# A change to a kernel

A Trainium2 kernel in raw Bass. Each change is traced through the code before it is run; then its result is given, and at the end why.

## The inputs

From the reference program:

~~~python
D_MODEL = 1024
BATCH = 1
SEQ = 512
DEPTH = 2
HEAD_DIM = 64
ROPE_THETA = 10000.0
Q_BLOCK = 128
A_HEADS = 8
A_KV_HEADS = 2
A_WINDOW = 128
B_HEADS = 4
IDX_HEADS = 4
IDX_DIM = 64
IDX_TOPK_MAX = 256
IDX_W_SCALE = (IDX_HEADS * IDX_DIM) ** -0.5
C_HEADS = 4
C_NOPE = 64
C_ROPE = 32
C_V = 64
C_Q_RANK = 256
C_KV_RANK = 128
A_Q = A_HEADS * HEAD_DIM
A_KV = A_KV_HEADS * HEAD_DIM
B_Q = B_HEADS * HEAD_DIM
B_KV = HEAD_DIM
IDX_Q = IDX_HEADS * IDX_DIM
IN_SPLITS = (A_Q, A_KV, A_KV, B_Q, B_KV, B_KV, IDX_Q, IDX_DIM, IDX_HEADS, C_Q_RANK, C_KV_RANK, C_ROPE)
IN_COLS = A_Q + 2 * A_KV + B_Q + 2 * B_KV + IDX_Q + IDX_DIM + IDX_HEADS + C_Q_RANK + C_KV_RANK + C_ROPE
MIX_WIDTH = A_HEADS * HEAD_DIM + B_HEADS * HEAD_DIM + C_HEADS * C_V
N_EXPERTS = 16
N_GROUPS = 4
EXPERTS_PER_GROUP = N_EXPERTS // N_GROUPS
TOP_K = 2
D_EXPERT = 256
DEEPNORM_ALPHA = (2 * DEPTH) ** 0.25
DEEPNORM_BETA = (8 * DEPTH) ** -0.25
LN_EPS = 1e-5
RMS_EPS = 1e-6
N_A_LAYERS = DEPTH // 2
def setup_inputs(seed=0):
    out = dict(first_inputs(seed))
    for name, value in second_inputs(seed + 1).items():
        if name != "x":
            out[name + "_2"] = value
    return out
def setup_inputs(seed=0):
    import zlib
    import numpy as np
    out = dict(_drawn_inputs(seed))
    spreads = {}
    factors = {'attn_sinks': 6.903, 'c_q_norm_g': 8.0, 'c_kv_norm_g': 8.0}
    for name, (base, spread) in spreads.items():
        noise = np.random.default_rng([zlib.crc32(name.encode()), seed]).standard_normal(out[name].shape)
        drawn = base * np.exp(spread * noise) if base else spread * noise
        out[name] = __import__('jax').numpy.asarray(drawn.astype(out[name].dtype))
    for name, factor in factors.items():
        out[name] = (out[name] * factor).astype(out[name].dtype)
    return out
~~~

## The kernel

This version passes the check below. Parts that the changes do not touch are left out, as marked.

~~~python
from contextlib import ExitStack
import numpy as np
import concourse.bass as bass
from concourse import mybir
F32, F32R, I32 = mybir.dt.float32, mybir.dt.float32r, mybir.dt.int32
ALU = mybir.AluOpType
ACT = mybir.ActivationFunctionType
AX = mybir.AxisListType
P, T, D, L = 128, 512, 1024, 2
KD = D // P
NT = T // P
HD = 64
# ... lines 13 to 18 left out
GK = 11
MASKED = -1.0e30
# ... lines 21 to 24 left out
UNITS = 64
# ... lines 26 to 41 left out
def build_program(nc, a, out):
    keys_dram = [nc.dram_tensor(f"keys_scratch_{n}", (P, KD * T), F32R, kind="Internal").ap() for n in ("hi", "lo")]
    with ExitStack() as ctx:
        cursor = [(nc.sbuf_base + 63) // 64 * 64]
        def sb(name, shape, dt=F32):
            size = int(np.prod(shape[1:])) * 4
            t = nc.alloc_sbuf_tensor_at(name, shape, dt, offset=cursor[0])
            cursor[0] += (size + 31) // 32 * 32
            assert cursor[0] <= nc.sbuf_usable_end, name
            return t
# ... lines 52 to 66 left out
        at_sums = cursor[0]
# ... lines 68 to 70 left out
        at_tmp = cursor[0]
        tmp = sb("tmp", [P, 2, T])
        at_rot = cursor[0]
        rot = sb("rotated", [P, 2, T])
        ident, ones = sb("ident", [P, P]), sb("ones", [P, 1])
# ... lines 76 to 78 left out
        col = sb("attn_cols", [P, 4, 8])
# ... lines 80 to 123 left out
        def over(t, name, shape, dt=F32, at=0):
            cursor[0] = t + at
            return sb(name, shape, dt)
# ... lines 127 to 136 left out
        m_hi = [over(at_w_hi, f"moe_hi{i}", [P, M_SLOT], F32R, 4096 * i) for i in range(3)] + \
               [over(at_xs_hi, f"moe_hi{i}", [P, M_SLOT], F32R, 4096 * (i - 3)) for i in range(3, 6)]
        m_lo = [over(at_w_lo, f"moe_lo{i}", [P, M_SLOT], F32R, 4096 * i) for i in range(3)] + \
               [over(at_xs_lo, f"moe_lo{i}", [P, M_SLOT], F32R, 4096 * (i - 3)) for i in range(3, 6)]
        xt_hi, xt_lo = over(at_xs_hi, "x_rows_hi", [P, NT, D], F32R), over(at_xs_lo, "x_rows_lo", [P, NT, D], F32R)
        ht_hi, ht_lo = over(at_xs_hi, "h_turned_hi", [P, 2, 256], F32R, 12288), over(at_xs_lo, "h_turned_lo", [P, 2, 256], F32R, 12288)
        gt2 = over(at_sums, "gates_by_slot", [E, SLOTS])
        gates_t = over(at_rstd, "logits", [E, T])
        slot_row = over(at_rstd, "slot_row", [P, T])
        h_slot, sg_slot = over(at_tmp, "h_slot", [P, 2, 256]), over(at_rot, "silu_slot", [P, 2, 256])
# ... lines 147 to 149 left out
        po_hi, po_lo = sb("pooled_hi", [P, KD, T], F32R), sb("pooled_lo", [P, KD, T], F32R)
        cursor[0] = region0
        dtab = sb("d_tab", [P, 2, T])
# ... lines 153 to 165 stand in the diff
        AHEAD = [[F_SIZE[FIRST[q][0]] for q in range(4)], [W_FULL] * 4]
        ps = ctx.enter_context(nc.psum_tensor("ps", [P, 8, T], F32))
        STAT, RB, MB, CENTRE = 2, 3, 4, 0
        sem = lambda name: ctx.enter_context(nc.semaphore(name))
# ... lines 170 to 190 left out
        s_full, masked, p_exp, p_norm = sem("s_full"), sem("masked"), sem("p_exp"), sem("p_norm")
        pt_full, pt_copied = sem("pt_full"), sem("pt_copied")
        o_full, o_hi_done, o_split = sem("o_full"), sem("o_hi_done"), sem("o_split")
# ... lines 194 to 234 left out
        def batches():
            for qt in range(NT):
                k0 = max(qt - 1, 0)
                yield dict(sinks=True, tiles=slice(0, 4), at=qt * P, units=[
                    dict(q=heads[64 * h:64 * h + 64, t, qt * P:qt * P + P],
                         keys=[(heads[64 * h:64 * h + 64, 4, k0 * P:qt * P + P], 0)],
                         W=(qt - k0 + 1) * P, mask=mask_a[:, (0 if qt else P):2 * P], scale=0.125,
                         sink=4 * h + t, col=4 * h + t, o=P * t + 64 * h,
                         v=[va[:, b, 64 * h:64 * h + 64] for b in range(k0, qt + 1)]) for t in range(4) for h in range(2)])
            for qt in range(NT):
                yield dict(sinks=False, tiles=slice(6, 8), at=qt * P, units=[
                    dict(q=qc[0:96, h, qt * P:qt * P + P], keys=[(kc[0:96, h, 0:qt * P + P], 0)],
                         W=(qt + 1) * P, mask=mask_c[:, (3 - qt) * P:T], scale=96 ** -0.5, sink=None, col=h, o=64 * h,
                         v=[vc[:, b, 64 * h:64 * h + 64] for b in range(qt + 1)]) for h in range(4)])
            for qt in range(NT):
                yield dict(sinks=False, tiles=slice(4, 6), at=qt * P, units=[
                    dict(q=heads[64 * (h % 2):64 * (h % 2) + 64, 5 + h // 2, qt * P:qt * P + P],
                         keys=[(heads[64 * (h % 2):64 * (h % 2) + 64, 7, 0:qt * P + P], 0)],
# ... lines 253 to 262 stand in the diff
                               v=[dv[:, b, 3 * P * e + g * P + 64 * h:3 * P * e + g * P + 64 * h + 64]
                                  for b, g in ((0, 0), (1, 0), (2, 0), (3, 0), (c, 1), (c, 2))],
                               row=64 * h, at=c * P)
# ... lines 266 to 272 left out
            return (tmp, rot)[m // 2 % 2][:, m % 2, :]
        BA, UD = list(batches()), [list(units_d(e)) for e in range(2)]
        UN = [dict(un, B=B, last=i == len(ba["units"]) - 1) for B, ba in enumerate(BA) for i, un in enumerate(ba["units"])]
# ... lines 276 to 282 stand in the diff
            eng.wait_ge(sem_, value)
            eng.sem_inc(waited, 1)
        block = ctx.enter_context(nc.Block())
        @block.sync
        def _(sp):
            def load(jp, s, n, src):
                sp.wait_ge(w_split, 2 * jp + s + 1)
                sp.dma_start(stage[:, s, 0:n], src).then_inc(w_landed[s], 16)
            for s in range(2):
                half = slice(s * KD // 2, (s + 1) * KD // 2)
# ... lines 293 to 295 left out
            for dst, src in ((flat(tabs), a["tab"]), (tabc[:, :], a["tabc"]),
                             (mask_a[:, :], a["mask_a"]), (mask_c[:, :], a["mask_c"]), (tri[:, :], a["tri"]),
                             (ident[:, :], a["ident"]), (wr[:, :], a["w_router"]),
                             (rbias[:, :].rearrange("p (a n) -> p a n", a=1), a["rbias"].partition_broadcast(P)), (flat(ngain), a["ngain"])):
                sp.dma_start(dst, src).then_inc(const_landed, 16)
            for l in range(L):
                j = l * JL
                def first_weights(i):
                    kind, n = FIRST[i]
                    src = {"head": lambda: one(a["w_in"], l * 15 + 4 + n), "c": lambda: one(a["w_in"], l * 15 + n),
# ... lines 306 to 311 left out
                sp.dma_start(nsink[:, :].rearrange("p (a n) -> p a n", a=1), a["nsink"][bass.ds(l, 1), :].partition_broadcast(P)).then_inc(layer_landed, 16)
# ... lines 313 to 328 left out
                def gate_up_weights(st, i):
                    if st > 0:
                        sp.wait_ge(gu_lo, l * 4 * STEPS + 4 * (st - 1) + 2 * i + 2)
                    src = a["w_gu"][bass.ds(group_of(st // 4) * 16 + (l * 64 + st % 4 * 4), 4), :, 512 * i:512 * i + 512]
                    sp.dma_start(gu_stage[i][:, :, :], src.rearrange("c p n -> p c n")).then_inc(gu_landed[i], 16)
                def down_weights(st, i):
                    if st > 0:
                        sp.wait_ge((dn_lo, dn_lo_pool)[i], l * STEPS + st)
                    src = a["w_dn"][bass.ds(group_of(st // 4) * 8 + (l * 32 + 4 * i), 4), :, 256 * (st % 4):256 * (st % 4) + 256]
                    sp.dma_start(staged(4 + i), src.rearrange("c p n -> p c n")).then_inc(dn_landed[i], 16)
# ... lines 339 to 397 left out
        def _(pool):
# ... lines 399 to 444 left out
            for i, ms in enumerate(KEY_TILES):
                hold(pool, hk_split, ms[-1] + 1)
                for half, ahead, d in ((hs_hi, w2_hi, keys_dram[0]), (hs_lo, w2_lo, keys_dram[1])):
                    src = flat(ahead)[:, 0:3 * T] if i == 0 else flat(half)[:, (GK - KD + ms[0]) * T:(GK - KD + ms[-1] + 1) * T]
# ... lines 449 to 461 left out
        def _(pe):
# ... lines 463 to 580 left out
            def scores(un, n, banks):
                b = banks[n % len(banks)]
                q = un["q"] if isinstance(un["q"], list) else [un["q"]]
                for i, (k, at) in enumerate(un["keys"]):
                    w = k.shape[-1]
                    last = pe.matmul(ps[:, b + at // T, at % T:at % T + w], q[i], k, start=True, stop=True)
                last.then_inc(s_full, 1)
            def transposes(un, n, probs, bank, ring):
                for i in range(un["W"] // P):
                    last = pe.transpose(ps[:, bank + i // 4, (i % 4) * P:(i % 4) * P + P], probs[:, n % ring, i * P:i * P + P],
                                        ident[:, :])
                last.then_inc(pt_full, 1)
            def attend(l):
                c0, N = l * UNITS, len(UN)
                def mix(n):
                    un = UN[n]
                    ba, nb = BA[un["B"]], un["W"] // P
                    if un is UN[0] or UN[n - 1]["last"]:
                        if un["B"] >= 2:
                            pe.wait_ge(rows_ready, l * BATCHES + un["B"] - 1)
                    pe.wait_ge(pt_copied, c0 + n + 1)
# ... lines 602 to 604 left out
                    last.then_inc(o_full, 1)
# ... lines 606 to 614 left out
                for n in range(3):
                    scores(UN[n], n, S_BANKS)
                keep_clock(4, 4)
                for n in range(N + 5):
                    if n < N:
                        if n > 0 and BA[UN[n]["B"]]["sinks"]:
                            keep_clock(1, 4 + n % 2, 1)
                        pe.wait_ge(p_exp, c0 + n + 1)
                        transposes(UN[n], n, prob, 4 + n % 2, S_RING)
                    if n + 3 < N:
                        pe.wait_ge(masked, c0 + n + 1)
                        scores(UN[n + 3], n + 3, S_BANKS)
                    if 0 <= n - 1 < N:
                        mix(n - 1)
# ... lines 629 to 652 stand in the diff
                pe.wait_ge(dc_made, l + 1)
                pe.wait_ge(group_ready, l + 1)
                gh = pairs[:, 0, 64:84]
# ... lines 656 to 661 left out
                for k in range(4, KD):
                    for t in range(NT):
                        last = pe.transpose(ps[:, 4 + t, (k % 4) * P:(k % 4) * P + P], x[:, k, t * P:t * P + P], ident[:, :])
# ... lines 665 to 757 left out
            for l in range(L):
# ... lines 759 to 776 left out
                for i in range(2 if l == 0 else 4, 17):
                    late = {2: 2, 3: 2}.get(i // 2, 0) if l > 0 else 0
                    job(j + i // 2, i % 2, c + i // 2 - late, i % 2, xs_hi, xs_lo, M={"kr": 64, "vb": 68}.get(FIRST[i][0], P),
                        bank=FOUR_BANKS[i] if l > 0 and i < 6 else None)
# ... lines 781 to 913 left out
            def dilated():
                j, c = JS["dilated"], AS["dilated"]
                def two_pairs(p2):
                    n_rope, n_unit, n_v = L * N_ROPE + p2 * 12, L * UNITS + p2 * 16, p2 * 6
# ... lines 918 to 924 stand in the diff
                            if i == 3:
                                pe.wait_ge(hk_landed, 32)
                            if p2 + e + i == 0:
                                first_pair(j, c, FILL["dilated"], PAIRED["dilated"], lambda: norm_sums(SQ["dilated"]))
                                spread(NORM["dilated"], [RB])
                            elif p2 + e > 0 or i > 1:
                                job(jp + i // 2, i % 2, cp + i // 2 - late, i % 2, hi, lo)
                        for i in range(7 if e == 0 else 0):
                            if i < 6:
                                job(jp + 3 + i // 2, i % 2, cp + 3 + i // 2, i % 2, ks_hi, ks_lo)
                            if i >= 3:
                                pe.wait_ge(act_copied, L * COPIES + n_v + i - 2)
                            if i >= 1:
                                turn(2 * L + n_v + i - 1, (i - 1) % 2, P, 6 + (i - 1) % 2)
                        if e == 1:
                            keep_clock(5, 6)
                        pe.wait_ge(heads_ready, n_rope + 6 * e + 6)
                        pe.wait_ge(act_copied, L * COPIES + n_v + 6)
# ... lines 943 to 949 stand in the diff
                spread(NORM["dilated_out"], [RB])
                keep_clock(5)
            dense("ffn0")
# ... lines 953 to 958 left out
        def _(act):
            copy = lambda o, i: nc.scalar.activation(o, i, ACT.Copy)
            def split(jp, s, n, free_at=None):
# ... lines 962 to 964 left out
                copy(w_hi[:, s, 0:n], stage[:, s, 0:n]).then_inc(w_hi_done, 1)
            def split_first(jp, q, n=W_FULL, free_at=None):
# ... lines 967 to 969 left out
                copy(FOUR_HI[q][:, 0:n], stage[:, q % 2, 0:n]).then_inc(w_hi_done, 1)
# ... lines 971 to 973 left out
            def take_x(name):
                for m in range(KD):
# ... lines 976 to 979 left out
                    nc.scalar.activation(hi, t, ACT.Identity, scale=ngain[:, GAIN[name], m:m + 1]).then_inc(xs_hi_done, 1)
# ... lines 981 to 983 left out
            def layer_norm(f, g):
                for m in range(KD):
                    act.wait_ge(tile_ready, 8 * f + m + 1)
                    for o in (x[:, m, :], xs_hi[:, m, :]):
                        last = nc.scalar.activation(o, norm_tile(m), ACT.Identity, bias=lng[:, g + 1, m:m + 1],
                                                    scale=lng[:, g, m:m + 1])
                    last.then_inc(xs_hi_done, 1)
            def last_layer_norm():
                f = 2 * L
                for m in range(KD):
                    act.wait_ge(tile_ready, 8 * f + m + 1)
                    nc.scalar.activation(x[:, m, :], norm_tile(m), ACT.Identity, bias=lng[:, 3, m:m + 1], scale=lng[:, 2, m:m + 1])
                    nc.scalar.activation(xs_hi[:, m, :], norm_tile(m), ACT.Identity, bias=lng_f[:, 1, m:m + 1],
                                         scale=lng_f[:, 0, m:m + 1]).then_inc(xs_hi_done, 1)
# ... lines 998 to 1004 left out
            def attend(l):
                c0, N = l * UNITS, len(UN)
                def exps(n):
                    un = UN[n]
                    B, i, b = un["B"], un["col"], n % S_RING
                    act.wait_ge(masked, c0 + n + 1)
                    if n == 0 or UN[n - 1]["last"]:
                        if B >= 2:
                            act.wait_ge(rows_ready, l * BATCHES + B - 1)
                    nc.scalar.activation(prob[:, b, 0:un["W"]], prob[:, b, 0:un["W"]], ACT.Exp, bias=nmax[:, B % 2, i:i + 1],
                                         scale=-1.0, accum_out=sums_a[:, B % 2, i:i + 1]).then_inc(p_exp, 1)
                    if un["last"] and BA[B]["sinks"]:
                        act.wait_ge(sink_in, l * NT + B + 1)
                        nc.scalar.activation(sink_e[:, B % 2, :], sink_e[:, B % 2, :], ACT.Exp).then_inc(sink_done, 1)
                for n in range(2):
                    exps(n)
                for n in range(N + 6):
                    if n + 2 < N:
                        exps(n + 2)
                    if n < N:
                        W = UN[n]["W"]
                        act.wait_ge(pt_full, c0 + n + 1)
                        if n >= 2:
                            act.wait_ge(o_full, c0 + n - 1)
                        copy(probt[:, n % 2, 0:W], ps[:, 4 + n % 2, 0:W]).then_inc(pt_copied, 1)
                    if n - 5 in LAST:
                        B = LAST.index(n - 5)
                        ba = BA[B]
                        act.wait_ge(ot_full, l * BATCHES + B + 1)
                        nt = ba["tiles"].stop - ba["tiles"].start
# ... lines 1035 to 1060 stand in the diff
            def silu_pair(jp, ap, n, s0, s1):
                split(jp + 1, 0, s0, 2 * ap + 1)
                act.wait_ge(gate_scaled, n + 1)
                nc.scalar.activation(sg[:, :], tmp[:, 0, :], ACT.Silu).then_inc(sg_ready, 1)
                split(jp + 1, 1, s1, 2 * ap + 2)
            def down_squares(n0, j1, c1, n_w, after, Y=y):
                with act.Fori(0, 3) as i:
                    for s in range(2):
                        split(j1 + i, s, n_w, 2 * (c1 + i) + s + 1)
                        act.wait_ge(acc_free[s], c1 + 2 + i)
                        square(n0 + 2 * i + s, s, Y[:, bass.ds(2 * i + s, 1), :])
# ... lines 1072 to 1096 left out
            def rows_high(l, half):
                act.wait_ge(xt_full, 2 * l + half + 1)
                for t in range(NT):
                    if half == 0 and t in (0, 3):
                        act.wait_ge(routed, l * (KD - 1) + (1 if t == 0 else KD - 1))
                    copy(xt_hi[:, t, half * T:half * T + T], ps[:, 4 + t, :]).then_inc(xt_hi_done, 1)
            def moe(l):
                gu0, st0 = l * 4 * STEPS, l * STEPS
                def hi(st, u):
# ... lines 1106 to 1110 left out
                    copy(parts(m_hi[u]), staged(u)).then_inc(gu_hi if u < 4 else dn_hi, 1)
# ... lines 1112 to 1119 left out
                copy(g_hi[:, :], rt[:, 0, :]).then_inc(g_hi_done, 1)
                by_tile = lambda ap: ap.rearrange("p (a n) -> p a n", n=P)
                for k in range(KD):
                    b, at = 4 * (k % 2), slice(k * P, k * P + P)
                    act.wait_ge(xg_full, 4 * (l * KD + k) + 1)
                    copy(xg_hi[:, 0:NT, at], by_tile(ps[:, b, :])).then_inc(xg_by_act, 1)
                    act.wait_ge(xg_full, 4 * (l * KD + k) + 4)
                    copy(xg_lo[:, NT:NTILES, at], by_tile(ps[:, b + 3, 0:SLOTS - T])).then_inc(xg_by_act, 1)
# ... lines 1128 to 1130 left out
                copy(gt2[:, T:SLOTS], ps[0:E, 1, 0:SLOTS - T]).then_inc(gt_copied, 1)
                act.wait_ge(row_full, l + 1)
                copy(slot_row[:, :], ps[:, 3, :]).then_inc(row_copied, 1)
# ... lines 1134 to 1164 left out
            for l in range(L):
                j, c = l * JL, l * AL
                act.preload_act_table(ACT.Exp)
                def index_relu(n):
# ... lines 1169 to 1172 left out
                    nc.scalar.activation(rl[:, n % 2, 0:(qt + 1) * P], ps[:, 6 + n % 2, 0:(qt + 1) * P], ACT.Relu,
                                         scale=1.0 / 16).then_inc(ix_relu, 1)
                for i in range(17):
                    kind, n = FIRST[i]
                    bank = FOUR_BANKS[i] if l > 0 and i < 6 else i % 2
# ... lines 1178 to 1194 left out
                    elif kind in ("va", "vb"):
                        N = P if kind == "va" else 68
# ... lines 1197 to 1246 left out
            def dense(name, after):
# ... lines 1248 to 1255 left out
                for g in range(2):
                    jg, c_g, n_g = j + 15 * g, c + 15 * g, 22 * n + GK * g
                    i0 = 2 - 2 * g
                    if name == "ffn2" and g == 0:
                        for ms in KEY_TILES:
                            silu_pair(jg + i0, c_g + i0, n_g + i0, W_FULL, W_FULL)
                            for m in ms:
                                act.wait_ge(hk_ready, m + 1)
                                copy(by_class(key_place(m)[0], True), by_class(y[:, m, :])).then_inc(hk_hi_done, 1)
# ... lines 1265 to 1285 left out
            for m in range(8):
# ... lines 1287 to 1289 left out
                act.wait_ge(c_tile, 3 * L + m + 1)
                copy(po_hi[:, m, :], tmp[:, m % 2, :]).then_inc(k_hi_done, 1)
            for m in range(8):
# ... lines 1293 to 1295 left out
                nc.scalar.activation(xs_hi[:, m, :], ps[:, m % 2, :], ACT.Identity, scale=pgain[:, m:m + 1]).then_inc(xs_hi_done, 1)
# ... lines 1297 to 1304 left out
            for p2 in range(2):
                for e in range(2):
                    jp, cp = j + p2 * 9 + 6 * e, c + p2 * 9 + 6 * e
                    for i in range(6):
                        first = p2 + e == 0 and i < 2
                        if not first:
                            split(jp + 1 + i // 2, i % 2, W_FULL, 2 * cp + i + 1)
                        if p2 + e == 0 and i in (2, 3):
                            act.wait_ge(acc_free[i % 2], cp + 2)
                        rotate(2 * cp + i, i % 2, PAIRED["dilated"][i] if first else i % 2)
                    for i in range(7 if e == 0 else 0):
                        if i < 6:
                            act.wait_ge(acc_full, 2 * cp + 7 + i)
                            copy(rot[:, i % 2, :], ps[:, i % 2, :]).then_inc(v_evacuated, 1)
                            act.drain().then_inc(acc_free[i % 2], 1)
                            split(jp + 4 + i // 2, i % 2, W_FULL, 2 * cp + 7 + i)
                        if i >= 1:
                            act.wait_ge(v_turned, 2 * L + p2 * 6 + i)
# ... lines 1323 to 1329 stand in the diff
        def _(v):
            V = nc.vector
            tt, ts, stt = V.tensor_tensor, V.tensor_scalar, V.scalar_tensor_tensor
            def split(jp, s, n):
                v.wait_ge(w_hi_done, 2 * jp + s + 1)
                tt(w_lo[:, s, 0:n], stage[:, s, 0:n], w_hi[:, s, 0:n].bitcast(F32), ALU.subtract).then_inc(w_split, 1)
            def split_first(jp, q, n=W_FULL):
                v.wait_ge(w_hi_done, 2 * jp + q + 1)
                tt(FOUR_LO[q][:, 0:n], stage[:, q % 2, 0:n], FOUR_HI[q][:, 0:n].bitcast(F32), ALU.subtract).then_inc(w_split, 1)
# ... lines 1339 to 1379 left out
            def low_part(name, m):
# ... lines 1381 to 1384 left out
                stt(lo, t, ngain[:, GAIN[name], m:m + 1], hi, ALU.mult, ALU.subtract).then_inc(xs_ready, 1)
            def attention_norm(n, f, n0):
# ... lines 1387 to 1395 left out
                for i in range(KD + 3):
# ... lines 1397 to 1401 left out
                    if i >= 3:
                        v.wait_ge(xs_hi_done, 8 * f + i - 2)
                        tt(xs_lo[:, i - 3, :], x[:, i - 3, :], xs_hi[:, i - 3, :].bitcast(F32), ALU.subtract).then_inc(xs_ready, 1)
# ... lines 1405 to 1425 left out
            def rope(a2, r, b, dst, cos, sin, bank=None):
                bank = b if bank is None else bank
# ... lines 1428 to 1438 left out
            def attend(l, rounds):
                c0, N = l * UNITS, len(UN)
                ROUND_UNITS = ([n for n in range(32) if n % 4 < 3] + list(range(32, 48, 2)))[:len(rounds)]
                def mask_scores(n):
                    un = UN[n]
                    b, W = n % S_RING, un["W"]
                    if n >= S_RING:
                        v.wait_ge(pt_full, c0 + n - S_RING + 1)
                    hold(v, s_full, c0 + n + 1)
                    init = 3.0e38 if un["sink"] is None else nsink[:, un["sink"]:un["sink"] + 1]
                    V.tensor_tensor_reduce(prob[:, b, 0:W], ps[:, S_BANKS[n % 3], 0:W], un["mask"], -un["scale"], init, ALU.add, ALU.min,
                                           nmax[:, un["B"] % 2, un["col"]:un["col"] + 1]).then_inc(masked, 1)
                    if un["last"] and BA[un["B"]]["sinks"]:
                        s_ = un["B"] % 2
                        v.drain()
                        tt(sink_e[:, s_, :], nmax[:, s_, :], nsink[:, :], ALU.subtract).then_inc(sink_in, 1)
                def normalise(B):
                    ba, s_ = BA[B], B % 2
                    nh = len(ba["units"])
                    v.wait_ge(p_exp, c0 + LAST[B] + 1)
                    total = sums_a[:, s_, 0:nh]
                    if ba["sinks"]:
                        v.wait_ge(sink_done, l * NT + B + 1)
                        tt(total, total, sink_e[:, s_, :], ALU.add)
                        v.drain()
                    V.reciprocal(rinv[:, s_, 0:nh], total)
                    v.drain()
                    v.wait_ge(o_full, c0 + LAST[B] + 1)
                    if B >= 2:
                        v.wait_ge(ot_full, l * BATCHES + B - 1)
                    r = rinv[:, s_, 0:nh]
                    if ba["sinks"]:
                        o, src = (ap.rearrange("p (t h d) -> p t h d", t=4, h=2) for ap in (rows_o[:, s_, :], ps[:, 6 + s_, :]))
                        r = r.rearrange("p (h t) -> p t h", h=2).unsqueeze(3).to_broadcast([P, 4, 2, 64])
                    else:
                        o, src = (ap[:, 0:256].rearrange("p (h d) -> p h d", h=4) for ap in (rows_o[:, s_, :], ps[:, 6 + s_, :]))
                        r = r.unsqueeze(2).to_broadcast([P, 4, 64])
                    tt(o, src, r, ALU.mult).then_inc(rows_ready, 1)
                def low(B):
# ... lines 1478 to 1481 left out
                    tt(xs_lo[:, at[0], at[1]], ps[:, 0, 0:nt * P].rearrange("p (a n) -> p a n", n=P),
                       xs_hi[:, at[0], at[1]].bitcast(F32), ALU.subtract).then_inc(ot_split, 1)
                for n in range(2):
                    mask_scores(n)
                for n in range(N + 8):
                    if n + 2 < N:
                        mask_scores(n + 2)
                    if n - 3 in LAST:
                        normalise(LAST.index(n - 3))
                    if n in ROUND_UNITS:
                        top_round(rounds[ROUND_UNITS.index(n)])
                    elif n == ROUND_UNITS[-1] + 1:
                        v.drain()
                        for qt in range(1, NT):
                            work = maskb[:, qt, 0:(qt + 1) * P]
                            ts(work, work, TAKEN * 0.99, MASKED, ALU.is_gt, ALU.mult)
                        v.drain()
# ... lines 1499 to 1528 stand in the diff
                if add:
                    tt(ym, ym, ps[:, s:s + 1, :], ALU.add).then_inc(acc_free[s], 1)
                else:
                    ts(ym, ps[:, s:s + 1, :], 1.0, None, ALU.mult).then_inc(acc_free[s], 1)
# ... lines 1533 to 1555 left out
            def router(l):
                v4 = lambda i: rt[:, i, :].rearrange("p (g e) -> p g e", e=TOKG)
                scores, biased, rank, chosen = rt[:, 2, :], rt[:, 3, :], rt[:, 4, :], rt[:, 5, :]
# ... lines 1559 to 1735 left out
            for l in range(L):
# ... lines 1737 to 1743 left out
                def index_sum(n):
                    qt, h = IX[n]
                    work, src, wcol = maskb[:, qt, 0:(qt + 1) * P], rl[:, n % 2, 0:(qt + 1) * P], vb[:, qt, 64 + h:65 + h]
# ... lines 1747 to 1924 left out
            def reduce_angles(i):
# ... lines 1926 to 1939 left out
                ts(o, o, PI_BELOW, -PI_BELOW, ALU.min, ALU.max).then_inc(tab_in, 1)
                v.drain()
            def keys_input(ms):
                for m in ms:
                    stt(y[:, m, :], x[:, m, :], ngain[:, GAIN["keys"], m:m + 1], rstd[:, :], ALU.mult, ALU.mult).then_inc(hk_ready, 1)
                for m in ms:
                    v.wait_ge(hk_hi_done, m + 1)
                    hi, lo = key_place(m)
                    tt(by_class(lo, True), by_class(y[:, m, :]), by_class(hi, True).bitcast(F32), ALU.subtract).then_inc(hk_split, 1)
# ... lines 1949 to 1955 left out
            def pooled_low(m):
                v.wait_ge(k_hi_done, m + 1)
                tt(po_lo[:, m, :], tmp[:, m % 2, :], po_hi[:, m, :].bitcast(F32), ALU.subtract).then_inc(k_ready, 1)
            for m in range(KD):
# ... lines 1960 to 1967 left out
                src = u0
                for i in range(g + 1):
# ... lines 1970 to 1972 left out
                    src = dst
# ... lines 1974 to 1979 left out
                tt(t[:, 0:16], t[:, 0:16], u0[:, 16:32], ALU.subtract).then_inc(c_tile, 1)
# ... lines 1981 to 1998 left out
            for p2 in range(2):
                for e in range(2):
                    jp, cp = j + p2 * 9 + 6 * e, c + p2 * 9 + 6 * e
                    for i in range(6):
                        first = p2 + e == 0 and i < 2
                        if not first:
                            split(jp + 1 + i // 2, i % 2, W_FULL)
                        rope(2 * cp + i, L * N_ROPE + p2 * 12 + 6 * e + i, i % 2, dq[:, i:i + 1, :],
                             *(q_tab if i < 3 else (cos, sin)), PAIRED["dilated"][i] if first else None)
                    for i in range(6 if e == 0 else 0):
# ... lines 2009 to 2016 stand in the diff
                   ps[:, s:s + 1, :].rearrange("p a (c i) -> p a c i", c=4), 1.0, None, ALU.mult).then_inc(acc_free[s], 1)
            out_tiles(j + 19, c + 18, 4 * P, "ffn3", yd, False, back_in_order)
            residual("dilated_out", yd, False, "ffn3")
            dense("ffn3", None)
def tiles(w):
    k = w.shape[0] // P
    return w.reshape(k, P, -1).transpose(1, 0, 2).reshape(P, -1)
def columns(w):
    return np.stack([tiles(w[:, i:i + P]) for i in range(0, w.shape[1], P)])
# ... lines 2026 to 2028 left out
def first_constants():
    pos = np.arange(T)
    row = np.arange(P)
# ... lines 2032 to 2045 left out
    mask_d = np.full((P, 4, T + 2 * P), MASKED)
# ... lines 2047 to 2057 left out
    return dict(tab=f(tab).reshape(P, -1), tabc=f(tabc), mask_a=f(mask_a), mask_c=f(mask_c), tri=f(tri),
                ident=np.eye(P, dtype=np.float32), mask_d=f(mask_d).reshape(P, -1), dcol=f(dcol), p_cnt=f(cnt))
def lay_out(i):
# ... lines 2061 to 2064 left out
    for l in range(L):
        o = np.cumsum([0, 512, 128, 128, 256, 64, 64, 256, 64, 4, 256, 128, 32])
        aq, ak, av, bq, bk, bv, iq, ik, iw, cq, ckv, ckr = (i["w_in"][l][:, o[n]:o[n + 1]] for n in range(12))
        pair = [aq[:, 64 * h:64 * h + 64] for t in range(4) for h in (t, 4 + t)]
# ... lines 2069 to 2086 left out
    cols = lambda v: v.reshape(-1, P).T
# ... lines 2088 to 2122 left out
~~~

## The check

Each version is built for the chip and then run in the instruction-level simulator with its race detector on. The run must end, and the outputs must be finite and agree with the reference within bounds. A version can fail by a data race, a semaphore race, a deadlock, NaN or inf, wrong values, a read of memory that it has not written, or a refusal by the build. The simulator fills memory that was never written with NaN and refuses most reads of bytes that still belong to an earlier tile. The race detector takes semaphore waits and drains, with what follows from them, as order. Queue order serves between TensorE's matmuls and transposes, except in the row-tile case below; on another engine it does not order a compute instruction's write after an earlier compute instruction's read, whatever the distance. It also counts as data races, when nothing orders them, two engines on one PSUM bank and 32-partition quadrant, reads included; two matmuls from different row tiles of one tiling mode into one bank and quadrant; and two Pool instructions in which different Q7 cores both read or both write the same 16 partitions, the cores being counted from each operand's start partition. A wait on an engine's compute instruction covers its earlier compute instructions. Most reads of SBUF or PSUM bytes last written under another tensor's name are refused, padding included.

## Change 1, to the kernel above

~~~diff
--- before.py
+++ after.py
@@ -153,13 +153,16 @@
         dcol = sb("d_cols", [P, 2])
         dq, dv = sb("d_heads", [P, 6, T]), sb("d_v", [P, NT, 768])
         mask_d = sb("mask_d", [P, NT, T + 2 * P])
-        dprob, dprobt = sb("d_prob", [P, 3, 768]), sb("d_prob_t", [P, 768])
+        dprob_a, dprobt_a = sb("d_prob", [P, 3, 768]), sb("d_prob_t", [P, 768])
         dm_hi, dm_lo = sb("d_mix_hi", [P, 4, T], F32R), sb("d_mix_lo", [P, 4, T], F32R)
         region3 = cursor[0]
         ks_hi, ks_lo = sb("k_in_hi", [P, KD, T], F32R), sb("k_in_lo", [P, KD, T], F32R)
         cursor[0] = region3
         yd = sb("y_dilated", [P, KD, T])
         w2_hi, w2_lo = sb("w_ahead_hi", [P, 2, W_FULL], F32R), sb("w_ahead_lo", [P, 2, W_FULL], F32R)
+        dprobt_b = sb("d_prob_t1", [P, 768])
+        dprob = [dprob_a[:, i, :] for i in range(3)] + [over(at_sums, "d_prob3", [P, 768], at=4096)[:, :]]
+        dprobt = [dprobt_a[:, :], dprobt_b[:, :], over(at_tmp, "d_prob_t2", [P, 768])[:, :], over(at_rot, "d_prob_t3", [P, 768])[:, :]]
         FOUR_HI = [w2_hi[:, 0, :], w2_hi[:, 1, :], w_hi[:, 0, 0:W_FULL], w_hi[:, 1, 0:W_FULL]]
         FOUR_LO = [w2_lo[:, 0, :], w2_lo[:, 1, :], w_lo[:, 0, 0:W_FULL], w_lo[:, 1, 0:W_FULL]]
         FOUR_BANKS = (0, 1, 5, 6, 7, 4)
@@ -253,10 +256,10 @@
                          W=(qt + 1) * P, mask=maskb[:, qt, 0:(qt + 1) * P], scale=0.125, sink=None, col=h, o=64 * h,
                          v=[vb[:, b, 0:64] for b in range(qt + 1)]) for h in range(4)])
         def units_d(e):
-            for h in range(2):
-                r = slice(64 * h, 64 * h + 64)
-                for c in range(4):
-                    cols = slice(c * P, c * P + P)
+            for c in range(4):
+                cols = slice(c * P, c * P + P)
+                for h in range(2):
+                    r = slice(64 * h, 64 * h + 64)
                     yield dict(q=[dq[r, g, cols] for g in range(3)],
                                keys=[(dq[r, 3, :], 0), (dq[r, 4, cols], T), (dq[r, 5, cols], T + P)],
                                W=T + 2 * P, mask=c, scale=0.125, sink=None,
@@ -276,7 +279,14 @@
         LAST = [n for n, un in enumerate(UN) if un["last"]]
         IX = [(qt, h) for qt in range(1, NT) for h in range(4)]
         S_BANKS, S_RING = (2, 3, 1), 4
-        D_BANKS, D_RING = (2, 4), 3
+        D_S, D_T, D_O = (1, 3), 5, 0
+        def wide_scores(n):
+            b = D_S[n % 2]
+            return ps[:, b:b + 2, :].rearrange("p b t -> p (b t)")
+        def wide_turned(n):
+            return ps[:, D_T:D_T + 3, :].rearrange("p b t -> p (b t)")[:, 768 * (n % 2):768 * (n % 2) + 768]
+        def wide_out(pair):
+            return ps[:, D_O, 256 * (pair % 2):256 * (pair % 2) + P]
         KEY_TILES = [(0, 1, 2), (3, 4, 5), (6, 7)]
         waited = sem("waited")
         def hold(eng, sem_, value):
@@ -629,24 +639,43 @@
                     if n - 4 in LAST:
                         turn_rows(LAST.index(n - 4))
             def attend_wide(U, c0):
-                N, d0 = len(U), c0 - L * UNITS
-                for n in range(2):
-                    scores(U[n], n, D_BANKS)
+                N, d0 = len(U) // 2, c0 - L * UNITS
+                def pair_scores(p):
+                    both = [U[2 * p], U[2 * p + 1]]
+                    for i in range(3):
+                        for h in range(2):
+                            k, at = both[h]["keys"][i]
+                            o = wide_scores(h)[:, at:at + k.shape[-1]]
+                            last = pe.matmul(o, both[h]["q"][i], k, start=True, stop=True)
+                            if i == 2:
+                                last.then_inc(s_full, 1)
+                def pair_turned(p):
+                    for n in (2 * p, 2 * p + 1):
+                        pe.wait_ge(p_norm, d0 + n + 1)
+                        if n >= 2:
+                            pe.wait_ge(pt_copied, c0 + n - 1)
+                        for i in range(6):
+                            last = pe.transpose(wide_turned(n)[:, i * P:i * P + P], dprob[n % 4][:, i * P:i * P + P], ident[:, :])
+                        last.then_inc(pt_full, 1)
+                def pair_mix(p):
+                    pe.wait_ge(pt_copied, c0 + 2 * p + 2)
+                    if p >= 2:
+                        pe.wait_ge(o_split, d0 // 2 + p - 1)
+                    for i in range(6):
+                        for h in range(2):
+                            last = pe.matmul(wide_out(p)[64 * h:64 * h + 64, :], U[2 * p + h]["v"][i],
+                                             dprobt[(2 * p + h) % 4][:, i * P:i * P + P], start=i == 0, stop=i == 5)
+                    last.then_inc(o_full, 1)
+                pair_scores(0)
                 keep_clock(2, 6)
-                for n in range(N):
-                    un, nb = U[n], U[n]["W"] // P
-                    pe.wait_ge(p_norm, d0 + n + 1)
-                    transposes(un, n, dprob, 6, D_RING)
-                    if n + 2 < N:
-                        pe.wait_ge(masked, c0 + n + 1)
-                        scores(U[n + 2], n + 2, D_BANKS)
-                    pe.wait_ge(pt_copied, c0 + n + 1)
-                    if n >= 2:
-                        pe.wait_ge(o_split, d0 + n - 1)
-                    for i in range(nb):
-                        last = pe.matmul(ps[un["row"]:un["row"] + 64, n % 2, 0:P], un["v"][i], dprobt[:, i * P:i * P + P],
-                                         start=(i == 0), stop=(i == nb - 1))
-                    last.then_inc(o_full, 1)
+                for p in range(N + 1):
+                    if p + 1 < N:
+                        pe.wait_ge(masked, c0 + 2 * p + 2)
+                        pair_scores(p + 1)
+                    if p < N:
+                        pair_turned(p)
+                    if p >= 1:
+                        pair_mix(p - 1)
             def moe(l, c):
                 gu0, st0 = l * 4 * STEPS, l * STEPS
                 keep_clock(4, 0)
@@ -918,7 +947,7 @@
                     for e in range(2):
                         jp, cp = j + p2 * 9 + 6 * e, c + p2 * 9 + 6 * e
                         if p2 + e > 0:
-                            pe.wait_ge(o_split, p2 * 16 + 8 * e)
+                            pe.wait_ge(o_split, p2 * 8 + 4 * e)
                         for i in range(6):
                             hi, lo = (xs_hi, xs_lo) if i < 3 else (ks_hi, ks_lo)
                             late = 1 if p2 + e == 0 and i in (2, 3) else 0
@@ -943,7 +972,7 @@
                         attend_wide(UD[e], n_unit + 8 * e)
                 for p2 in range(2):
                     two_pairs(p2)
-                pe.wait_ge(o_split, 32)
+                pe.wait_ge(o_split, 16)
                 with_stats(SQ["dilated_out"],
                            lambda m: job(j + 18 + m // 2, m % 2, c + 18 + m // 2, m % 2, dm_hi, dm_lo, K=4))
                 keep_clock(3)
@@ -1035,26 +1064,31 @@
                         copy(xs_hi[:, ba["tiles"], ba["at"]:ba["at"] + P],
                              ps[:, 0, 0:nt * P].rearrange("p (a n) -> p a n", n=P)).then_inc(ot_hi_done, 1)
             def attend_wide(U, c0, hi_of):
-                N, d0 = len(U), c0 - L * UNITS
+                N, d0 = len(U) // 2, c0 - L * UNITS
+                o0 = L * UNITS + d0 // 2
                 def exps(n):
-                    un, b = U[n], n % D_RING
+                    b = n % 4
                     act.wait_ge(masked, c0 + n + 1)
-                    nc.scalar.activation(dprob[:, b, 0:un["W"]], dprob[:, b, 0:un["W"]], ACT.Exp, bias=col[:, b, 0:1],
+                    nc.scalar.activation(dprob[b], dprob[b], ACT.Exp, bias=col[:, b, 0:1],
                                          scale=-1.0, accum_out=col[:, b, 1:2]).then_inc(p_exp, 1)
+                def turned(n):
+                    act.wait_ge(pt_full, c0 + n + 1)
+                    if n >= 4:
+                        act.wait_ge(o_full, o0 + n // 2 - 1)
+                    copy(dprobt[n % 4], wide_turned(n)).then_inc(pt_copied, 1)
                 exps(0)
-                for n in range(N + 1):
-                    if n + 1 < N:
-                        exps(n + 1)
-                    m = n - 1
-                    if m >= 0:
-                        act.wait_ge(o_full, c0 + m + 1)
-                        copy(hi_of(U[m]), ps[U[m]["row"]:U[m]["row"] + 64, m % 2, 0:P]).then_inc(o_hi_done, 1)
-                    if n < N:
-                        W = U[n]["W"]
-                        act.wait_ge(pt_full, c0 + n + 1)
-                        if n >= 1:
-                            act.wait_ge(o_full, c0 + n)
-                        copy(dprobt[:, 0:W], ps[:, 6:8, :].rearrange("p b t -> p (b t)")[:, 0:W]).then_inc(pt_copied, 1)
+                exps(1)
+                for p in range(N + 1):
+                    if p < N:
+                        turned(2 * p)
+                    if p + 1 < N:
+                        exps(2 * p + 2)
+                        exps(2 * p + 3)
+                    if p < N:
+                        turned(2 * p + 1)
+                    if p >= 1:
+                        act.wait_ge(o_full, o0 + p)
+                        copy(hi_of(U[2 * p - 2]), wide_out(p - 1)).then_inc(o_hi_done, 1)
             def silu(n):
                 act.wait_ge(gate_scaled, n + 1)
                 nc.scalar.activation(sg[:, :], tmp[:, 0, :], ACT.Silu).then_inc(sg_ready, 1)
@@ -1323,7 +1357,7 @@
                             copy(dv[:, :, P * (i - 1):P * i],
                                  ps[:, 6 + (i - 1) % 2, :].rearrange("p (t n) -> p t n", t=4)).then_inc(act_copied, 1)
                     attend_wide(UD[e], L * UNITS + p2 * 16 + 8 * e,
-                                lambda un: dm_hi[un["row"]:un["row"] + 64, bass.ds(2 * p2 + e, 1), un["at"]:un["at"] + P])
+                                lambda un: dm_hi[:, 2 * p2 + e, un["at"]:un["at"] + P])
             down_squares(SQ["dilated_out"], j + 19, c + 18, 4 * P, "ffn3", yd)
             dense("ffn3", None)
         @block.vector
@@ -1499,30 +1533,33 @@
                     if n - 7 in LAST:
                         low(LAST.index(n - 7))
             def attend_wide(U, c0, hi_of, lo_of):
-                N, d0 = len(U), c0 - L * UNITS
+                N, d0 = len(U) // 2, c0 - L * UNITS
                 def mask_scores(n):
-                    b, W, bank = n % D_RING, U[n]["W"], D_BANKS[n % 2]
-                    if n >= D_RING:
-                        v.wait_ge(pt_full, c0 + n - D_RING + 1)
+                    b = n % 4
+                    if n >= 4:
+                        v.wait_ge(pt_full, c0 + n - 3)
                     hold(v, s_full, c0 + n + 1)
-                    src = ps[:, bank:bank + 2, :].rearrange("p b t -> p (b t)")[:, 0:W]
-                    V.tensor_tensor_reduce(dprob[:, b, 0:W], src, mask_d[:, U[n]["mask"], :], -U[n]["scale"], 3.0e38, ALU.add, ALU.min,
+                    V.tensor_tensor_reduce(dprob[b], wide_scores(n)[:, 0:768], mask_d[:, U[n]["mask"], :], -U[n]["scale"], 3.0e38, ALU.add, ALU.min,
                                            col[:, b, 0:1]).then_inc(masked, 1)
+                def normalise(n):
+                    b = n % 4
+                    v.wait_ge(p_exp, c0 + n + 1)
+                    V.reciprocal(col[:, b, 3:4], col[:, b, 1:2])
+                    v.drain()
+                    ts(dprob[b], dprob[b], col[:, b, 3:4], None, ALU.mult).then_inc(p_norm, 1)
                 mask_scores(0)
-                for n in range(N + 1):
-                    if n < N:
-                        b, W = n % D_RING, U[n]["W"]
-                        v.wait_ge(p_exp, c0 + n + 1)
-                        V.reciprocal(col[:, b, 3:4], col[:, b, 1:2])
-                        v.drain()
-                        ts(dprob[:, b, 0:W], dprob[:, b, 0:W], col[:, b, 3:4], None, ALU.mult).then_inc(p_norm, 1)
-                    if n + 1 < N:
-                        mask_scores(n + 1)
-                    m = n - 1
-                    if m >= 0:
-                        v.wait_ge(o_hi_done, d0 + m + 1)
-                        tt(lo_of(U[m]), ps[U[m]["row"]:U[m]["row"] + 64, m % 2, 0:P], hi_of(U[m]).bitcast(F32),
-                           ALU.subtract).then_inc(o_split, 1)
+                mask_scores(1)
+                for p in range(N + 2):
+                    for h in range(2):
+                        if p < N:
+                            normalise(2 * p + h)
+                    for h in range(2):
+                        if p + 1 < N:
+                            mask_scores(2 * p + 2 + h)
+                    if p >= 2:
+                        un = U[2 * (p - 2)]
+                        v.wait_ge(o_hi_done, d0 // 2 + p - 1)
+                        tt(lo_of(un), wide_out(p - 2), hi_of(un).bitcast(F32), ALU.subtract).then_inc(o_split, 1)
             def out_tile(ap, s, m, Y, add):
                 v.wait_ge(acc_full, 2 * ap + s + 1)
                 ym = Y[:, bass.ds(m, 1), :]
@@ -2009,8 +2046,8 @@
                         split(jp + 4 + i // 2, i % 2, W_FULL)
                     v.wait_ge(mask_landed, 16)
                     attend_wide(UD[e], L * UNITS + p2 * 16 + 8 * e,
-                                lambda un: dm_hi[un["row"]:un["row"] + 64, bass.ds(2 * p2 + e, 1), un["at"]:un["at"] + P],
-                                lambda un: dm_lo[un["row"]:un["row"] + 64, bass.ds(2 * p2 + e, 1), un["at"]:un["at"] + P])
+                                lambda un: dm_hi[:, 2 * p2 + e, un["at"]:un["at"] + P],
+                                lambda un: dm_lo[:, 2 * p2 + e, un["at"]:un["at"] + P])
             def back_in_order(ap, s, m, Y, add):
                 v.wait_ge(acc_full, 2 * ap + s + 1)
                 ts(Y[:, bass.ds(m, 1), :].rearrange("p a (i c) -> p a c i", c=4),
~~~

### Trace

1. The hunks, in order.
- Allocation: `dprob` becomes a list of four 768-column slots (three old ones and `d_prob3` at `at_sums`+4096). `dprobt` becomes four slots (the old one, `d_prob_t1` in region3, and overlays on `tmp` and `rot`).
- `units_d`: order changes to c outer, h inner, so units 2p and 2p+1 are the two heads of one column block.
- Banks: `D_S = (1, 3)`, `D_T = 5`, `D_O = 0`, with helpers `wide_scores`, `wide_turned`, `wide_out`.
- PE `attend_wide`: works in pairs; touches `s_full`, `masked`, `p_norm`, `pt_full`, `pt_copied`, `o_split`, `o_full`.
- PE waits on `o_split`: 32 becomes 16, and `p2 * 16 + 8 * e` becomes `p2 * 8 + 4 * e`.
- ACT `attend_wide`: exps, turned copies, and one high-part copy per pair.
- `hi_of` and `lo_of` now cover 128 partitions.
- DVE `attend_wide`: masks, normalises and one low-part subtract per pair.

2. Slots and space. A slot is 768*4 = 3072 bytes. `tmp` and `rot` have 2*512*4 = 4096 bytes each, so the overlays fit. `col` is `[P, 4, 8]`, so b = 0..3 is legal. `d_prob_t1` adds 3072 bytes after `w_ahead_lo`. The size of the block at `at_sums`, `W_FULL` and the usable end are left out, so no total can be formed.

3. First writes of the new names. `d_prob3` is first written by the DVE mask of n = 3 and then read by `exps(3)` after `masked`. `d_prob_t1`, `d_prob_t2` and `d_prob_t3` are written by ACT's `copy(dprobt[n % 4], wide_turned(n))` for n = 1, 2, 3, all 768 columns, before `pair_mix`. Is the overlay on `tmp` still in use by rope? The copy follows `pt_full`, which follows `p_norm`, which DVE issues after its rope work. On the way out, DVE's last wait on `o_hi_done` follows the last `o_full`, so the mixes have read the overlays. Closed.

4. Counts. With 8 units per call, N = 4. For e=0, p2=0, d0 = 0 and `o0` = 128. `o_full` rises by 4 per call, and the next call has d0 = 8, so `o0` = 132. This agrees. `o_split` also rises by 4 per call: `p2 * 8 + 4 * e` gives 4, 8, 12, and 16 at the end. Over 16 pairs this closes.

5. Can the four queues block?
- PE p=0 waits for `masked` at c0+2, which DVE supplies with masks 0 and 1 before its loop. It then does scores of pair 1 and turned 0, 1.
- DVE: normalise 0, 1; masks 2, 3; normalise 2, 3; mask 4 needs `pt_full` c0+1 and `s_full` c0+5.
- PE p=1 needs `masked` c0+4, already supplied, and gives scores of pair 2.
- ACT: turned 0, exps 2, 3, turned 1; then turned 2, exps 4, 5, turned 3, then the wait for `o_full` o0+1, which PE gives in `pair_mix(0)` at p=1 after turned 2, 3.
- PE p=3, `pair_mix(2)`, waits for `o_split` d0//2+1. DVE gives it at p=2 after masks 6 and 7, whose scores PE issued at p=2.
- Last trips: `pair_mix(3)` waits for `o_split` d0//2+2, given at DVE p=3 after ACT's second high copy.
No cycle.

6. Score banks. `wide_scores(0)` uses banks 1 and 2, `wide_scores(1)` banks 3 and 4. The two heads sit on partitions 0-63 and 64-127, hence in different row tiles, but each writes its own banks. Pair p+1 waits for `masked` c0+2p+2, so both reads by DVE are done. Could head 0 of one pair and head 1 of another share a bank? No, n % 2 fixes the bank. Closed by `pe.wait_ge(masked, c0 + 2 * p + 2)`.

7. Transpose banks. `wide_turned(n)` cuts banks 5-7 (1536 columns) in halves. Even n takes columns 0-767: bank 5 in full and bank 6 columns 0-255. Odd n takes 768-1535: bank 6 columns 256-511 and bank 7 in full. Bank 6 belongs to both halves, on all 128 partitions. Does anything keep PE off bank 6 while ACT reads the other half?
- n=0: PE writes banks 5 and 6, `pt_full` c0+1. ACT then runs `copy(dprobt[0], wide_turned(0))`, reading bank 6.
- n=1: PE waits only for `p_norm` d0+2, because `if n >= 2` is false. `p_norm` 2 comes from DVE after `p_exp` c0+2, and ACT issued `exps(1)` before `turned(0)`. That wait therefore does not cover the copy. The i=0 transpose writes bank 6 columns 256-383.
- The copy of unit 0 and the transposes of unit 1 have no path between them in either direction: the copy needs only `pt_full` c0+1.
- n=2: PE waits for `pt_copied` c0+1, which covers unit 0. Unit 1's copy reads bank 6 too. `p_norm` for n=2 follows `exps(2)`, which ACT issues before `turned(1)`. `pair_mix(0)`, with its wait for c0+2, stands after `pair_turned(1)`. Unordered again.
- n=7: waits for `pt_copied` c0+6, not c0+7, so unit 6's copy is free as well.
The Trainium skill's PSUM page says that two engines on one bank and quadrant collide even at disjoint columns, and tells authors to guard by bank × quadrant. This is a bank conflict.

8. Output bank. `wide_out` gives both pairs bank 0, columns 0-127 and 256-383. `pair_mix(1)` waits for `pt_copied` c0+4 and no `o_split`. ACT makes that copy (`turned(3)`) before it reads `wide_out(0)` for `o_hi_done`. So PE can write bank 0 while ACT or DVE reads pair 0. For p=2 the wait is for the split of pair 0 only, while pair 1 may still be read. ACT's high copy of pair 1 (after `o_full` o0+2) is likewise unordered with DVE's subtract of pair 0. The removed code alternated banks with `n % 2`. A second conflict of the same kind.

9. Remaining places. In the mix the stationary `v` has K=128 and M=64, so outputs at partitions 0-63 and 64-127 fill different quadrants; each `start` clears its own quadrants only. The accumulations of the two heads do not disturb each other. The DVE subtract has one PSUM input and one SBUF input, which is legal. `mask_scores(n)` for n=4 reuses slot 0 after `pt_full` c0+1, which covers the transposes that read it. ACT's `turned(4)` reuses `dprobt[0]` after `o_full` o0+1. Both close.

10. Weighing. Slots, counts, progress and values all hold as far as the lines show. What fails is bank ownership: bank 6 between PE's transposes of unit 1 and ACT's copy of unit 0, met first in the first dilated call, then bank 0 from `pair_mix(1)` on. The missing order exists on every schedule, since no wait links the two accesses. The forecast is that the race detector reports a PSUM bank conflict, with bank 6 the first candidate.

Verdict before the run: it fails with a data race (chance of passing: 3 in 100).

### Result

The version failed with a data race.

~~~text
PsumBankConflict: PSUM bank conflict (core 0): Activation READ(ps) and the earlier PE WRITE(ps) both use PSUM bank 6, partitions 0-31, and nothing orders them: the earlier instruction is PE instruction #10830 and engine Activation is only synchronized with PE instructions through #10828.
Prior Instruction I-12346 :  PE Matmult out=[dt.float32@ps_set+3456:[[4096, 128], [1, 128]]] in=[dt.float32@ident_61_set:[[128, 128], [1, 128]], dt.float32@d_prob_151_set+896:[[2304, 128], [1, 128]]] start_tensor_calc=True stop_tensor_calc=True is_transpose=True tile_size=(128, 128) tile_position=(0, 0) 
Current Instruction I-18249 : ACT Activation wait:S[pt_full]>=129 out=[dt.float32@d_prob_t_152_set:[[768, 128], [1, 768]]] in=[dt.float32@ps_set+2560:[[4096, 128], [1, 768]], 0, 1, 0] func=ActivationFunctionType.Copy  update:S[pt_copied]++1
~~~

## Trying a fix

Step 7 found it: `pt_full` >= 129 is unit 0's copy from `ps_set+2560`, bank 5 onward; `ps_set+3456` is bank 6, column 384, unit 1's transpose from `d_prob_151_set+896`. The transposes must wait for the preceding copy. Step 8's bank 0 slip gets the same cure: each mix waits for the preceding pair's split.

~~~diff
--- before.py
+++ after.py
@@ -653,6 +653,6 @@
                     for n in (2 * p, 2 * p + 1):
                         pe.wait_ge(p_norm, d0 + n + 1)
-                        if n >= 2:
-                            pe.wait_ge(pt_copied, c0 + n - 1)
+                        if n >= 1:
+                            pe.wait_ge(pt_copied, c0 + n)
                         for i in range(6):
                             last = pe.transpose(wide_turned(n)[:, i * P:i * P + P], dprob[n % 4][:, i * P:i * P + P], ident[:, :])
@@ -660,6 +660,6 @@
                 def pair_mix(p):
                     pe.wait_ge(pt_copied, c0 + 2 * p + 2)
-                    if p >= 2:
-                        pe.wait_ge(o_split, d0 // 2 + p - 1)
+                    if p >= 1:
+                        pe.wait_ge(o_split, d0 // 2 + p)
                     for i in range(6):
                         for h in range(2):
~~~

Bank 6 passes from each copy to the next transposes, and bank 0 from each DVE split to the next mix. The new risk is a deadlock. `pair_mix(p - 1)` needs the split of pair p-2, which DVE reaches after masks 2p+2 and 2p+3; PE has already issued their scores. Unit 2p's copy precedes the new exps on ACT. No count changes. Left-out lines leave overlay space and bank 1 handover uncertain, so passing is likely but not sure. Chance of passing: 85 in 100.

The patched version passed the check.

The pass confirms the two waits together, though no run tested the `o_split` hunk alone and the patched version was not run on a chip. They cure the shared banks. Given up are the overlap of one unit's transposes, even those that touch only bank 5 or 7, with the preceding copy, and of one pair's mix with the preceding pair's evacuation. The printed lines show no other place to mend.

## Why change 1 failed

The deciding rule, that two engines on one bank and quadrant conflict even at disjoint columns, comes from the check's text. The Trainium skill's PSUM page gives it too, with error 1004 and wrong read data, so a chip would be harmed if the accesses met in time. Before the change, each mix waited for its unit's `pt_copied` ahead of the next transposes, and outputs alternated between banks 0 and 1.

The trace in hindsight. Steps 7 and 8 decided it. The message confirms step 7's first pair of accesses; step 8's bank 0 conflict follows from the code, but the run stopped before showing it, and the patched version closes both at once. The patched version keeps every queue's order and only strengthens waits, and it ran to the end, which supports step 5's finding of no cycle. Step 2 left the space total open because sizes are left out, but the build accepted the layout. Step 3's claim about rope rests partly on left-out lines; the pass agrees with it.

To carry over. When a PSUM ring is packed into slots that are not whole banks, list the banks of each slot and require an order, by a wait or by what follows from one, after the other engine's last access to any bank and 32-partition quadrant that the slots share, not only to the slot's own columns.
